# A change to a kernel

A Trainium2 kernel in raw Bass. Each change is traced through the code before it is run; then its result is given, and at the end why.

## The inputs

From the reference program:

~~~python
D_MODEL = 1024
BATCH = 1
SEQ = 1024
DEPTH = 4
DEC_BATCH = 1
DEC_SEQ = 32
PAST_LEN = 512
CHUNK = 64
N_MIXERS = 3
Q_BLOCK = 128
EPS = 1e-6
NEG = -1e30
MIX_W = D_MODEL
MEM_TOKENS = 256
MEM_HEADS = 4
MEM_HEAD_DIM = 64
MEM_W = MEM_HEADS * MEM_HEAD_DIM
BRANCH_W = MIX_W - MEM_W
GATE_W = MIX_W
A_HEADS = 12
A_HEAD_DIM = 64
A_BAND_CHUNKS = 8
A_PAST_ROWS = A_BAND_CHUNKS * CHUNK
A_REL_CLIP = 128
B_HEADS = 6
B_HEAD_DIM = 64
B_V_DIM = 2 * B_HEAD_DIM
C_HEADS = 12
C_NOPE = 64
C_ROPE = 32
C_V = 64
C_Q_LORA = 384
C_KV_LORA = 256
ROPE_BASE = 10000.0
N_A = (DEPTH + 2) // 3
N_B = (DEPTH + 1) // 3
N_C = DEPTH // 3
IN_A = 3 * A_HEADS * A_HEAD_DIM + MEM_W + GATE_W
IN_B = 2 * B_HEADS * 2 * B_HEAD_DIM + B_HEADS * B_V_DIM + MEM_W + GATE_W
IN_C = C_Q_LORA + C_KV_LORA + C_ROPE + MEM_W + GATE_W
kernel_name = "hybrid_chunk_stream_encoder_step"
~~~

The reference program's inputs, by name, type and shape:

~~~text
x_prompt: float32 [1, 1024, 1024]
x_sample: float32 [1, 32, 1024]
cache_a_k: float32 [2, 1, 512, 12, 64]
cache_a_v: float32 [2, 1, 512, 12, 64]
cache_b_k: float32 [1, 1, 512, 6, 2, 64]
cache_b_v: float32 [1, 1, 512, 6, 128]
cache_c_lat: float32 [1, 1, 512, 256]
cache_c_rope: float32 [1, 1, 512, 32]
cache_mem_k: float32 [4, 1, 256, 4, 64]
cache_mem_v: float32 [4, 1, 256, 4, 64]
mem_prompt: float32 [1, 256, 1024]
norm_g: float32 [4, 1024]
final_g: float32 [1024]
mem_norm_g: float32 [4, 1024]
w_mem_kv: float32 [4, 1024, 512]
w_out: float32 [4, 1024, 1024]
w_in_a: float32 [2, 1024, 3584]
rel_bias_a: float32 [2, 257, 12]
w_in_b: float32 [1, 1024, 3584]
lambda_b: float32 [1, 4, 64]
subln_g_b: float32 [1, 128]
w_in_c: float32 [1, 1024, 1952]
q_norm_g_c: float32 [1, 384]
kv_norm_g_c: float32 [1, 256]
w_uq_c: float32 [1, 384, 1152]
w_ukv_c: float32 [1, 256, 1536]
~~~

## The kernel

This version passes the check below. Parts that the changes do not touch are left out, as marked.

~~~python
import math
from contextlib import ExitStack
import numpy as np
import concourse.bass as bass
from concourse import mybir
F32 = mybir.dt.float32
F32R = mybir.dt.float32r
ALU = mybir.AluOpType
ACT = mybir.ActivationFunctionType
D = 1024
KT = D // 128
SEQ, DEC, PAST = 1024, 32, 512
TOK = SEQ + DEC
KEYS = TOK + PAST
MEMT = 256
CHUNK_TOK = TOK // 3
CHUNK_KEY = KEYS // 4
DEPTH, CHUNK = 4, 64
BAND = 640
EPS = 1e-6
NEG = -1e30
Q_LORA, KV_LORA, ROPE = 384, 256, 32
SCALE_64 = 64.0 ** -0.5
SCALE_C = 96.0 ** -0.5
KINDS = "ABCA"
LAM_INIT = 0.8 - 0.6 * math.exp(-0.3 * 1)
PASSES = ((0, 0), (0, 1), (1, 0))
PV_PASSES = ((0, 0), (1, 0), (0, 1))
G_NORM, G_FINAL, G_MEM, G_SUB, G_Q, G_KV = 0, 32, 40, 72, 73, 76
N_GAINS = 78
PROB = 4928
class Tile:
    def __init__(self, q0, rows, segs, bias0):
        self.q0, self.rows, self.segs, self.bias0 = q0, rows, segs, bias0
        self.width = segs[-1][1] + segs[-1][2]
class Chunk:
    def __init__(self, cells, rects, mults):
        self.cells, self.rects, self.mults = cells, rects, mults
class Unit:
    def __init__(self, job, g, tiles, chunks, q0, qn):
        self.job, self.g, self.tiles, self.chunks = job, g, tiles, chunks
        self.q0, self.qn = q0, qn
        self.size = 2 * sum(t.width for t in tiles)
        self.decoded = g == 4
class Job:
    def __init__(self, n, kind, layer, index, tile):
        self.n, self.kind, self.layer, self.index, self.tile = n, kind, layer, index, tile
        self.v_turned, self.sides = [], {}
        self.units = units_of(self)
class Side:
    def __init__(self, n, weight, k_tiles, what, a, cols, dst, job, chunk, chunks, bank):
        self.n, self.weight, self.k_tiles, self.what = n, weight, k_tiles, what
        self.a, self.cols, self.dst, self.job = a, cols, dst, job
        self.chunk, self.chunks, self.bank = chunk, chunks, bank
        self.before = None
def key_segments(first, count):
    return [(first + a, a, min(512, count - a)) for a in range(0, count, 512)]
def token_chunks(total, size):
    return [(a, min(size, total - a)) for a in range(0, total, size)]
# ... lines 60 to 78 left out
        listed = [(b, (0, 1)) for b in both] + [(b, (t,)) for t in range(2) for b in alone[t]]
# ... lines 80 to 110 left out
    kind = job.kind
# ... lines 112 to 128 left out
def units_of(job):
    out = []
    for g in (0, 1, 2, 3) if job.kind == "M" else (1, 2, 0, 3):
        tiles, spans = prompt_tiles(job.kind, g)
        out.append(Unit(job, g, tiles, prompt_chunks(job.kind, spans), 256 * g, 256))
    return out + [decoded_unit(job)]
V_TURNS = {"M": [(0, [0, 128, 256, 384], 128)]}
V_TURNS["A"] = V_TURNS["B"] = [(0, [0, 128, 256, 384], 128), (4, [512, 640, 768, 896], 128), (12, [SEQ], DEC)]
V_TURNS["C"] = V_TURNS["A"] + [(8, [TOK, TOK + 128, TOK + 256, TOK + 384], 128)]
THIRDS, QUARTERS, KEY_QUARTERS = (token_chunks(TOK, CHUNK_TOK), token_chunks(TOK, TOK // 4),
                                  token_chunks(KEYS, CHUNK_KEY))
OPERANDS = {
    "M": [("mq", KT, THIRDS)],
    "A": [("q", KT, THIRDS), ("k", KT, THIRDS), ("v", KT, THIRDS)],
    "C": [("uqe", 3, THIRDS), ("uqo", 3, QUARTERS), ("ck", 2, KEY_QUARTERS), ("cv", 2, KEY_QUARTERS)],
}
OPERANDS["B"] = OPERANDS["A"]
C_ORDER = [("uqe", 0), ("ck", 0), ("uqe", 1), ("uqe", 2), ("ck", 1), ("uqo", 0), ("uqo", 1), ("ck", 2), ("uqo", 2),
           ("ck", 3), ("uqo", 3), ("cv", 0), ("cv", 1), ("cv", 2), ("cv", 3)]
C_CONV = {1: [(0, 0)], 2: [(0, 1)], 3: [(0, 2)], 4: [(0, 3), (1, 0)], 5: [(1, 1)], 6: [(1, 2)], 7: [(1, 3)]}
LATENT_ORDER = (5, 0, 1, 2, 3, 4)
BESIDE = {"M": (0, 1, 1, 0, 0), "A": (2, 1, 3, 2, 1), "B": (2, 1, 3, 2, 1), "C": (3, 4, 3, 4, 1)}
LATE_GATES = (3, 4, 5)
AHEAD = {"M": 1, "A": 0, "B": 0, "C": 0}
OUT_ORDER = {"C": (6, 7, 0, 1, 2, 3, 4, 5), "A": (6, 0, 1, 2, 3, 4, 5, 7)}
OUT_ORDER["B"] = OUT_ORDER["A"]
OUT_EARLY = {"C": (6,), "A": (6, 0, 1, 2, 3, 4, 5)}
OUT_EARLY["B"] = OUT_EARLY["A"]
OUT_POOL = (6, 0, 1, 2, 3, 4)
OUT_PARTS = {"A": (1, 1, 1, 2, 1), "B": (0, 2, 1, 2, 1)}
class Plan:
    def __init__(self):
        self.order = []
# ... lines 162 to 174 left out
    def phase(self, name, **more):
        more["before"] = dict(turns=self.n_turns, scores=self.n_scores, unit=self.unit_done,
                              side=self.sides[-1] if self.sides else None)
        self.order.append(("phase", self.n_phases, name, more))
        self.n_phases += 1
    def weight(self, source, index, k_tiles, late=False):
        n = len(self.weights)
        self.weights.append((source, index, k_tiles, late))
        return n
    def used(self, *weights):
        for w in weights:
            if w + 2 < len(self.weights) and not self.weights[w + 2][3]:
                self.split(w + 2)
    def split(self, n):
        self.order.append(("wsplit", n))
        if n + 2 < len(self.weights) and not self.weights[n + 2][3]:
            self.order.append(("wload", n + 2))
    def job(self, kind, layer, index, tile):
        j = Job(len(self.jobs), kind, layer, index, tile)
        j.before = self.jobs[-1] if self.jobs else None
        j.stored_before = self.stored
        if kind in "AB":
# ... lines 197 to 213 left out
        return j
    def side(self, weight, k_tiles, what, a, cols, dst, job, chunk, chunks, bank):
        s = Side(len(self.sides), weight, k_tiles, what, a, cols, dst, job, chunk, chunks, bank)
        s.before, s.unit_before = self.bank_held[bank], self.unit_done
        self.bank_held[bank] = s
        self.sides.append(s)
        return s
    def operand_sides(self, job, bank_of):
        listed = [(what, kt, c, len(chunks), a, n) for what, kt, chunks in OPERANDS[job.kind]
                  for c, (a, n) in enumerate(chunks)]
        if job.kind == "C" and job.index:
            listed.sort(key=lambda x: C_ORDER.index((x[0], x[2])))
        out = []
        for what, kt, c, chunks, a, n in listed:
            s = self.side(job.operand_weights[what], kt, what, a, n, None, job, c, chunks, bank_of(len(out)))
            job.sides.setdefault(what, []).append(s)
            out.append(s)
        return out
    def out_sides(self, layer, weights):
        return [self.side(w, KT - 1, "opart", a, cols, f, layer, c, 3, 1)
                for f, w in enumerate(weights) for c, (a, cols) in enumerate(THIRDS)]
    def part(self, s, part, parts):
        self.order.append(("part", s, part, parts))
        if part == parts - 1 and s.chunk == s.chunks - 1 and s.what != "mem":
            if s.what in ("k", "v"):
                self.order.append((s.what + "store", s.job))
            self.last_side[s.weight] = s
            if s.what == "latent":
                self.latent[s.dst] = s
            self.used(s.weight)
    def scores(self, u, t):
        tile = u.tiles[t]
        n = self.n_scores
        self.n_scores += 1
        banks = (0, 1) if tile.width > 512 else (t % 2,)
        found = [self.score_bank[b] for b in banks if self.score_bank[b] is not None]
        for b in banks:
            self.score_bank[b] = n
        tile.n, tile.after, tile.at = n, max(found) if found else None, 512 * banks[0]
        self.order.append(("S", u, t))
    def times_v(self, u, c):
        if c == 0:
            u.o_before = self.bank_held[0]
            self.bank_held[0] = u
        self.order.append(("pv", u, c))
    def turn(self, u, c):
        u.chunks[c].a, u.chunks[c].p = self.n_turns, self.n_pairs
        self.n_turns += 1
        self.n_pairs += 1
        self.order.append(("turn", u, c))
    def v_turn(self, job, v):
        job.v_turned.append(self.n_turns)
        self.n_turns += 1
        self.order.append(("vt", job, v))
    def memory(self, layer, t):
        self.part(self.side(None, KT, "mem", 0, MEMT, 4 * layer + t, None, t, 4, t % 2), 0, 1)
    def sum_of_squares(self, u):
        u.sum_turn = self.n_turns
        self.sum_turns[self.n_turns] = u
        self.n_turns += 1
        self.order.append(("bsum", u))
    def stream(self, jobs, late=(), out=(), gates=()):
        order = self.order
        first = jobs[0]
# ... lines 278 to 280 left out
            if nxt.kind == "M" and j.kind != "M":
                count, ahead = (count[0] + ahead, *count[1:]), 0
            ends = [ahead + sum(count[:i + 1]) for i in range(5)]
            for u, a, n in zip(j.units, [ahead] + ends, count):
                beside[u.n] = (nxt, a, n)
        units = [u for j in jobs for u in j.units]
        for t in range(2):
            self.scores(units[0], t)
        for v in range(len(V_TURNS[first.kind])):
            self.v_turn(first, v)
        if first.kind in "AB":
            order.append(("vconv", first))
        order += [("N", units[0], 0), ("N", units[0], 1)]
        listed = []
        ahead = 2 if gates else AHEAD[jobs[1].kind]
# ... lines 296 to 338 left out
    def early_y(self, layer, tiles):
        for k in tiles:
            self.order.append(("ysplit", layer, k))
            if k < 2:
                self.order.append(("xreload", layer, k))
    def unit(self, u, prev, nxt, sides, jobs, out=()):
        order = self.order
        job, n = u.job, len(u.chunks)
# ... lines 347 to 421 left out
def course():
# ... lines 423 to 425 left out
    for layer, kind in enumerate(KINDS):
# ... lines 427 to 473 left out
    for layer, x in enumerate(layers):
        kind = x["kind"]
        memory = [p.job("M", layer, j, 6 + j) for j in range(2 if kind == "C" else 1)]
        mixers = [p.job(kind, layer, i, i) for i in range(6)]
# ... lines 478 to 500 left out
        if kind == "C":
# ... lines 502 to 510 left out
                                (3, 1): [("csum", "cq", 0), ("csum", "cq", 1), ("csquare", "cq", 2)],
                                (3, 2): [("csum", "cq", 2), ("croot", "cq")] + [("cscale", "cq", k) for k in range(3)],
                                (4, 0): [("csquare", "lat", 0)],
                                (4, 1): [("csum", "lat", 0)]}.get((t, c), [])
                if t == 5:
                    p.phase("key_rope")
            p.order += [("chalves", "cq", k) for k in range(3)]
            p.order.append(("csquare", "lat", 1))
            p.phase("latent_cache")
            for i, s in enumerate(p.operand_sides(mixers[0], lambda c: c % 2)):
                p.part(s, 0, 1)
                if i == 0:
                    p.order += [("csum", "lat", 1), ("croot", "lat")]
                if i == 2:
                    p.order += [("cscale", "lat", 0), ("cscale", "lat", 1)]
                if i == 4:
                    p.order += [("chalves", "lat", 0), ("chalves", "lat", 1)]
                if i == 10:
                    p.order += [("bprep", mixers[0]), ("conv", mixers[0], 0, [0, 1, 2, 3])]
            p.order.append(("conv", mixers[0], 1, [0, 1, 2, 3]))
            p.stream(mixers, x["out"][:2])
        else:
            p.stream(memory[:1] + mixers + memory[1:], out=x["out"][:2])
        if layer < DEPTH - 1:
            p.phase("memload", layer=layer + 1)
        first = 0 if kind == "C" else 2
# ... lines 537 to 563 left out
    def __init__(self, sem):
        self.sem, self.value, self.final, self.values = sem, 0, 0, {}
    def mark(self, *key, by=1):
        self.value += by
        self.values[key] = self.value
        return self.sem
    def upto(self, *key):
        return self.sem, self.values.get(key, 0) if not self.final else self.values[key]
    def all(self):
        return self.sem, self.final
class Counting:
    def __getattr__(self, name):
        return self
    def __call__(self, *args, **more):
        return self
def encoder(nc, x_in, mem_in, w8, wc_q, wc_kv, gains_in, lambda_in, rel_in, kcache, vcache, lat_cache,
# ... lines 580 to 583 left out
    def sbuf(name, free, dtype=F32, at=None):
        size = 4 * int(np.prod(free))
        where = place[0] if at is None else at
        if at is None:
            place[0] += -(-size // 32) * 32
        return nc.alloc_sbuf_tensor_at(name, [128, *free], dtype, offset=where)
# ... lines 590 to 598 left out
    k_sp = sbuf("k_split", [2, KEYS], F32R)
# ... lines 600 to 612 left out
    c_queries = sbuf("c_queries", [3, TOK], F32, at=place[0] + 8 * PAST)
# ... lines 614 to 644 left out
    cq_v = h_flat[:, cq_at:cq_at + 6 * TOK].rearrange("p (s k t) -> p s k t", s=2, k=3)
    ko_at = cq_at + 6 * TOK
    ko_v = h_flat[:, ko_at:ko_at + 2 * KEYS].rearrange("p (s t) -> p s t", s=2)
# ... lines 648 to 654 left out
    def halves_of_v(kind, rows, block, n):
        if kind == "B":
            return [split_v(v_flat[0:rows, 128 * (13 * x + block):128 * (13 * x + block + n)]) for x in range(2)]
        return v_hi[0:rows, block:block + n, :, 0:64], v_lo[0:rows, block:block + n]
# ... lines 659 to 663 left out
    s_ps = [ctx.enter_context(nc.psum_tensor(f"scores{i}", [128, 1024], F32)) for i in range(2)]
    t_ps = [ctx.enter_context(nc.psum_tensor(f"turned{i}", [128, 512], F32)) for i in range(2)]
    acc = [ctx.enter_context(nc.psum_tensor(f"acc{i}", [128, 512], F32)) for i in range(2)]
    pair_banks = [s_ps[i // 2][:, 512 * (i % 2):512 * (i % 2) + 512] for i in range(4)] + [t[:, :] for t in t_ps]
    signals = []
    def signal(name):
        signals.append(Signal(ctx.enter_context(nc.semaphore(name))))
        return signals[-1]
# ... lines 672 to 679 left out
    side_ready, side_read, side_turned = signal("side_ready"), signal("side_read"), signal("side_turned")
    pair_ready, pair_read = signal("pair_ready"), signal("pair_read")
    operand_hi, operand_lo = signal("operand_hi"), signal("operand_lo")
# ... lines 683 to 705 left out
    x_reloaded = [signal(f"x_reloaded{f}") for f in range(KT)]
    out_ready, out_added, x_stored = signal("out_ready"), signal("out_added"), signal("x_stored")
    memkv_stored, rotated = signal("memkv_stored"), signal("rotated")
    latcache_loaded, rope_loaded, latcache_hi, latcache_lo = (
        signal(n) for n in ("latcache_loaded", "rope_loaded", "latcache_hi", "latcache_lo"))
    keys_roped, odd_keys = signal("keys_roped"), signal("odd_keys")
    c_squared, c_summed, c_logged, c_rooted = (signal(n) for n in ("c_squared", "c_summed", "c_logged", "c_rooted"))
    c_normed, c_hi, c_lo, lat_stored = (signal(n) for n in ("c_normed", "c_hi", "c_lo", "lat_stored"))
    plan = course()
    out_tile = {w: (m["layer"], f) for t in plan.order if t[0] == "phase" and t[2] == "out"
                for m in (t[3],) for f, w in enumerate(m["weights"]) if f >= m["first"]}
    tail_weights = {w: f for t in plan.order if t[0] == "phase" and t[2] == "out"
                    for f, w in enumerate(t[3]["weights"][:t[3]["first"]])}
    pair_weights = {w: (t[3]["layer"], i) for t in plan.order if t[0] == "phase" and t[2] == "pair"
                    for i, w in enumerate(t[3]["weights"])}
    def norm_plan(what, layer):
        if what == "mem":
            return [mem_x[:, k, :] for k in range(KT)], D, [(0, MEMT)], []
        if what == "h":
            return [], D, THIRDS, [(y_sb[:, k, :], G_NORM + 8 * layer + k, h_v[:, 0, k, :], h_v[:, 1, k, :], None)
                                   for k in range(KT)]
        if what == "final":
            return [], D, THIRDS, [(y_sb[:, k, :], G_FINAL + k, None, None, y_out[k * 128:(k + 1) * 128, :])
                                   for k in range(KT)]
    def latent_steps(what):
        if what == "cq":
            return [(c_tile[k], G_Q + k, cq_v[:, 0, k, :], cq_v[:, 1, k, :]) for k in range(3)], Q_LORA
        return [(c_tile[3 + k], G_KV + k, lat_v[:, 0, k, 0:TOK], lat_v[:, 1, k, 0:TOK]) for k in range(2)], KV_LORA
    def norm_slot(n):
        return raw[n % 2][:, 0:TOK], 2
    def key_parts(job, part):
        if job.kind == "M":
            return (slice(0, 256), slice(0, 2 * MEMT)) if part == 0 else (slice(256, TOK), None)
        return (slice(0, 512), slice(0, 512)) if part == 0 else (slice(512, TOK), slice(512, KEYS))
    def splits_of(job, part):
        if job.kind == "C":
            half, quarters = TOK // 2, slice(2 * part, 2 * part + 2)
            q, k = slice(part * half, part * half + half), slice(2 * part * CHUNK_KEY, 2 * (part + 1) * CHUNK_KEY)
            ko_split = [ko_v[0:64, s, :].rearrange("p (c n) -> p c n", c=4)[:, quarters, :] for s in range(2)]
            return [(qe_raw[:, q], q_sp[:, 0, q], q_sp[:, 1, q]),
                    (raw[1][0:64, k], k_sp[0:64, 0, k], k_sp[0:64, 1, k]),
                    (qo_raw[:, part, :], qo_sp[:, 0, q], qo_sp[:, 1, q]),
                    (ko_raw[0:64, quarters, :], ko_split[0], ko_split[1])]
        q, k = key_parts(job, part)
        out = [(q_raw[:, q], q_sp[:, 0, q], q_sp[:, 1, q])]
        if k is not None:
            out.append((raw[1][:, k], k_sp[:, 0, k], k_sp[:, 1, k]))
        return out
    def moving(s):
        if s.what == "mem":
            return lambda x, k: (mem_hi, mem_lo)[x][:, k, :]
        src = cq_v if s.what in ("uqe", "uqo") else lat_v if s.what in ("ck", "cv") else h_v
        return lambda x, k: src[:, x, k, s.a:s.a + s.cols]
    def stationary(s):
        if s.what == "mem":
            return mw_hi[:, s.dst % 4, :], mw_lo[:, s.dst % 4, :]
        return w_hi[:, s.weight % 2, :], w_lo[:, s.weight % 2, :]
    def y_lo_of(layer, k):
        if KINDS[layer] != "C" and k in OUT_POOL:
            return early_y_lo.upto(layer, k)
        return y_lo.upto(layer, k)
    def stat_at(u, t):
        return 4 * (u.n % 2) + 2 * t
    def sum_square(u, t):
        at = 32 + 2 * (u.n % 4) + t
        return stat[0:u.tiles[t].rows, at:at + 1]
    def last_turn(job):
        return job.v_turned[-1]
# ... lines 774 to 779 left out
        for item in plan.order:
# ... lines 781 to 918 left out
    def scalar_program(act):
# ... lines 920 to 975 left out
        for item in plan.order:
# ... lines 977 to 994 left out
            elif name == "phase":
# ... lines 996 to 1009 left out
                elif what == "out":
                    layer = more["layer"]
                    for k in OUT_ORDER[KINDS[layer]]:
                        if k not in OUT_EARLY[KINDS[layer]]:
                            act.wait_ge(*o_read.upto(plan.gated[layer, k].n))
                            act.activation(h_v[:, 0, k, :], y_sb[:, k, :], ACT.Copy).then_inc(y_hi.mark(layer, k), 1)
            elif name == "csquare":
                _, what, k = item
                if (what, k) == ("cq", 1):
                    act.wait_ge(*k_stored.upto("rope"))
                if (what, k) == ("cq", 0):
                    act.wait_ge(*keys_roped.upto("lo"))
                if (what, k) == ("cq", 2):
                    act.wait_ge(*c_summed.upto("cq", 0))
                if what == "lat":
                    act.wait_ge(*c_summed.upto("cq", 2 - k))
                act.wait_ge(*side_read.upto(plan.latent[k if what == "cq" else 3 + k].n))
                act.activation(raw[k % 2][:, 0:TOK], latent_steps(what)[0][k][0], ACT.Square).then_inc(
                    c_squared.mark(what, k), 1)
            elif name == "croot":
# ... lines 1030 to 1032 left out
                if what == "lat":
                    act.wait_ge(*c_normed.upto("cq", 2))
                for c, (a, cols) in enumerate(THIRDS):
                    act.activation(rstd[:, a:a + cols], pair_banks[c][:, 0:cols], ACT.Ln, scale=1.0 / width,
                                   bias=eps_sb).then_inc(c_logged.mark(what, c), 1)
                act.wait_ge(*c_logged.upto(what, 2))
                act.activation(rstd, rstd, ACT.Exp, scale=-0.5).then_inc(c_rooted.mark(what), 1)
            elif name == "chalves":
                _, what, k = item
                tile, _, hi, _ = latent_steps(what)[0][k]
                act.wait_ge(*c_normed.upto(what, k))
                act.activation(hi, tile, ACT.Copy).then_inc(c_hi.mark(what, k), 1)
            elif name == "xsquare":
                f = item[1]
# ... lines 1047 to 1050 left out
            elif name == "ysplit":
# ... lines 1052 to 1055 left out
                if KINDS[layer] == "B" and k < 6:
                    act.wait_ge(*b_normed.upto(plan.gated[layer, k].n))
                act.activation(h_v[:, 0, k, :], y_sb[:, k, :], ACT.Copy).then_inc(y_hi.mark(layer, k), 1)
            elif name == "msplit":
                _, layer, t = item
                act.wait_ge(*mw_loaded[t].upto(layer))
                act.activation(mw_hi[:, t, :], mw_raw[:, t, :], ACT.Copy).then_inc(mw_hi_made.mark(layer, t), 1)
            elif name == "mnorm":
                _, layer, k = item
# ... lines 1065 to 1097 left out
                ins.then_inc(turned_hi.mark(chunk.a), 1)
            elif name == "conv":
                _, job, part, which = item
                if part == 0 and which[0] == 0:
                    if job.kind == "C" and job.index == 0:
                        act.wait_ge(*lat_stored.upto(1))
                    if job.kind == "M" and job.index == 0:
                        act.wait_ge(*memkv_stored.upto(job.layer))
                        act.wait_ge(*rstd_stored.upto("mem"))
                    if job.before is not None:
                        act.wait_ge(*scores_ready.upto(job.before.units[-1].tiles[0].n))
                    if job.kind == "M":
                        act.wait_ge(*side_read.upto(job.sides["mq"][-1].n))
# ... lines 1111 to 1116 left out
                for i in which:
                    if i == len(splits):
                        break
                    if job.kind == "C" and i == 0:
                        act.wait_ge(*side_turned.upto(job.sides["uqe"][-1].n))
                    if job.kind == "C" and i == 1:
                        act.wait_ge(*side_read.upto(job.sides["ck"][2 * part + 1].n))
                    if job.kind == "C" and i == 2:
                        act.wait_ge(*side_turned.upto(job.sides["uqo"][2 * part + 1].n))
                    x, hi, _ = splits[i]
                    act.activation(hi, x, ACT.Copy).then_inc(operand_hi.mark(job.n, part, i), 1)
            elif name == "vt":
                _, job, v = item
# ... lines 1130 to 1174 left out
    def vector_program(dve):
# ... lines 1176 to 1189 left out
        def low_half_of_y(layer, k):
            dve.wait_ge(*y_hi.upto(layer, k))
            dve.tensor_tensor(h_v[:, 1, k, :], y_sb[:, k, :], h_v[:, 0, k, :].bitcast(F32),
                              ALU.subtract).then_inc(y_lo.mark(layer, k), 1)
        def rotate(key, x, dst, tmp):
            dve.tensor_tensor(tmp[64:96], x[96:128], rope_v[96:128], ALU.mult)
            dve.tensor_tensor(dst[64:96], x[64:96], rope_v[64:96], ALU.mult).then_inc(rotated.mark(*key, 1), 1)
            dve.wait_ge(*rotated.upto(*key, 1))
            dve.tensor_tensor(dst[64:96], dst[64:96], tmp[64:96], ALU.add).then_inc(rotated.mark(*key, 2), 1)
        for item in plan.order:
            name = item[0]
            if name == "phase":
                _, ph, what, more = item
                if what == "norm":
# ... lines 1204 to 1210 left out
                    for n, (tile, g, hi, lo, store) in enumerate(steps):
# ... lines 1212 to 1219 left out
                        if kind == "h":
                            for m in [n - 1] * (n > 0) + [n] * (n == len(steps) - 1):
                                dve.wait_ge(*normed_hi.upto(ph, m))
                                dve.tensor_tensor(steps[m][3], norm_slot(m)[0], steps[m][2].bitcast(F32),
                                                  ALU.subtract).then_inc(h_lo.mark(ph, m), 1)
                elif what == "latent_cache":
                    dve.wait_ge(*side_read.upto(more["before"]["side"].n))
                    dve.wait_ge(*latcache_loaded.upto("lat"))
                    dve.wait_ge(*rope_loaded.upto("rope"))
                    dve.tensor_copy(lat_v[:, 0, :, TOK:KEYS], c_cache[:, :, :]).then_inc(latcache_hi.mark(0), 1)
                    dve.wait_ge(*keys_roped.upto("lo"))
                    for half in range(2):
                        dve.tensor_copy(ko_v[64:128, half, :], k_sp[64:128, half, :].bitcast(F32)).then_inc(
                            odd_keys.mark(half), 1)
                elif what == "key_rope":
                    dve.wait_ge(*rope_loaded.upto("rope"))
                    dve.wait_ge(*side_read.upto(more["before"]["side"].n))
                    rotate(("keys",), pairs(c_rope[:, :]), pairs(raw[1][:, 0:TOK]), pairs(raw[0][:, 0:TOK]))
                    dve.wait_ge(*rotated.upto("keys", 2))
                    for row in (64, 96):
                        dve.tensor_copy(k_sp[row:row + 32, 0, :], raw[1][64:96, :]).then_inc(keys_roped.mark("hi"), 1)
                    dve.wait_ge(*keys_roped.upto("hi"))
                    dve.tensor_tensor(k_sp[64:96, 1, :], raw[1][64:96, :], k_sp[64:96, 0, :].bitcast(F32),
                                      ALU.subtract).then_inc(keys_roped.mark("first lo"), 1)
                    dve.wait_ge(*keys_roped.upto("first lo"))
                    dve.tensor_copy(k_sp[96:128, 1, :], k_sp[64:96, 1, :].bitcast(F32)).then_inc(keys_roped.mark("lo"), 1)
                elif what == "out":
                    layer = more["layer"]
# ... lines 1248 to 1291 left out
            elif name == "wsplit" and item[1] < 2:
                n = item[1]
                dve.wait_ge(*whi_made.upto(n))
                dve.tensor_tensor(w_lo[:, n, :], w_raw[:, n, :], w_hi[:, n, :].bitcast(F32),
                                  ALU.subtract).then_inc(wlo_made.mark(n), 1)
            elif name == "msplit" and item[1] == 0:
                _, layer, t = item
                dve.wait_ge(*mw_hi_made.upto(layer, t))
                dve.tensor_tensor(mw_lo[:, t, :], mw_raw[:, t, :], mw_hi[:, t, :].bitcast(F32),
                                  ALU.subtract).then_inc(mw_lo_made.mark(layer, t), 1)
            elif name == "cscale":
                _, what, k = item
                tile, g, _, _ = latent_steps(what)[0][k]
                dve.wait_ge(*c_rooted.upto(what))
                dve.scalar_tensor_tensor(out=tile, in0=tile, scalar=gains[:, g:g + 1], in1=rstd,
                                         op0=ALU.mult, op1=ALU.mult).then_inc(c_normed.mark(what, k), 1)
            elif name == "chalves":
                _, what, k = item
                tile, _, hi, lo = latent_steps(what)[0][k]
                dve.wait_ge(*c_hi.upto(what, k))
                dve.tensor_tensor(lo, tile, hi.bitcast(F32), ALU.subtract).then_inc(c_lo.mark(what, k), 1)
            elif name == "ysplit":
                _, layer, k = item
                if KINDS[layer] == "C" or k not in OUT_POOL:
                    low_half_of_y(layer, k)
            elif name == "mnorm":
                _, layer, k = item
# ... lines 1319 to 1324 left out
                for m in ([k - 1] * (k > 0) + [k] * (k == KT - 1)) * (layer == 0):
                    dve.wait_ge(*mem_hi_made.upto(layer, m))
                    dve.tensor_tensor(mem_lo[:, m, :], mem_x[:, m, :], mem_hi[:, m, :].bitcast(F32),
                                      ALU.subtract).then_inc(mem_lo_made.mark(layer, m), 1)
            elif name == "outtile":
                _, layer, f, _ = item
# ... lines 1331 to 1444 left out
    def pool_program(pool):
# ... lines 1446 to 1448 left out
        for item in plan.order:
# ... lines 1450 to 1461 left out
            elif name == "phase":
# ... lines 1463 to 1465 left out
                elif what == "operands" and more["kind"] == "C":
                    pool.wait_ge(*normed_hi.upto(norm_key, KT - 1))
                    pool.wait_ge(*memkv_stored.upto(more["layer"]))
                    pool.memset(v_hi[:, :, :, 64:128].bitcast(F32), 1.0).then_inc(ones_set.mark("values"), 1)
                elif what == "latent_cache":
                    pool.wait_ge(*latcache_hi.upto(0))
                    pool.tensor_tensor(lat_v[:, 1, :, TOK:KEYS], c_cache[:, :, :], lat_v[:, 0, :, TOK:KEYS].bitcast(F32),
                                       ALU.subtract).then_inc(latcache_lo.mark(0), 1)
            elif name == "msplit" and item[1] > 0:
                _, layer, t = item
                pool.wait_ge(*mw_hi_made.upto(layer, t))
                pool.tensor_tensor(mw_lo[:, t, :], mw_raw[:, t, :], mw_hi[:, t, :].bitcast(F32),
                                   ALU.subtract).then_inc(mw_lo_made.mark(layer, t), 1)
            elif name == "mnorm" and item[1] > 0:
                _, layer, k = item
                pool.wait_ge(*mem_hi_made.upto(layer, k))
                pool.tensor_tensor(mem_lo[:, k, :], mem_x[:, k, :], mem_hi[:, k, :].bitcast(F32),
                                   ALU.subtract).then_inc(mem_lo_made.mark(layer, k), 1)
            elif name == "conv":
                _, job, part, which = item
                splits = splits_of(job, part)
                for i in which:
                    if i == len(splits):
                        break
                    x, hi, lo = splits[i]
                    pool.wait_ge(*operand_hi.upto(job.n, part, i))
                    pool.tensor_tensor(lo, x, hi.bitcast(F32), ALU.subtract).then_inc(operand_lo.mark(job.n, part), 1)
            elif name == "vconv":
                job = item[1]
                pool.wait_ge(*vcached_hi.upto(job.n))
                hi, lo = halves_of_v(job.kind, 128, 8, 4)
                pool.tensor_tensor(lo, cached_v, hi.bitcast(F32), ALU.subtract).then_inc(vcached_lo.mark(job.n), 1)
            elif name == "ysplit":
                _, layer, k = item
                if KINDS[layer] != "C" and k in OUT_POOL:
                    pool.wait_ge(*y_hi.upto(layer, k))
                    pool.tensor_tensor(h_v[:, 1, k, :], y_sb[:, k, :], h_v[:, 0, k, :].bitcast(F32),
                                       ALU.subtract).then_inc(early_y_lo.mark(layer, k), 1)
            elif name == "square":
                _, layer, f = item
                if 1 <= f <= 6:
                    pool.wait_ge(*squared.upto("out", layer, f))
                    pool.tensor_tensor(raw[0][:, 0:TOK], raw[0][:, 0:TOK], raw[1][:, 0:TOK],
                                       ALU.add).then_inc(out_sq_added.mark(layer, f), 1)
    def tensor_program(pe):
# ... lines 1511 to 1513 left out
        def held_free(held):
            if isinstance(held, Side) and held.what == "opart":
                pe.wait_ge(*opart_added.upto(held.n))
            elif isinstance(held, Side) and held.what == "lgate":
                pe.wait_ge(*gate_made.upto(held.n))
            elif isinstance(held, Side):
                pe.wait_ge(*(side_turned if held.what in ("uqe", "uqo") else side_read).upto(held.n))
            elif held is not None:
                pe.wait_ge(*(o_gated if held.job.kind == "C" else o_read).upto(held.n))
        def turn_free(a):
            if a in plan.sum_turns:
                pe.wait_ge(*b_logged.upto(plan.sum_turns[a].n))
            elif a >= 0:
                pe.wait_ge(*turned_lo.upto(a))
        def sums(chunks, squares, first, last):
            for c, (a, n) in enumerate(chunks):
                ins = pe.matmul(pair_banks[c][:, 0:n], ones[:, :], squares[:, a:a + n], start=first, stop=last)
            return ins
# ... lines 1532 to 1554 left out
        for item in plan.order:
# ... lines 1556 to 1561 left out
                    tiles, _, chunks, _ = norm_plan(more["what"], more.get("layer", 0))
# ... lines 1563 to 1616 left out
            elif name == "csum":
                _, what, k = item
                pe.wait_ge(*c_squared.upto(what, k))
                if k == 0:
                    pe.wait_ge(*(scores_biased.upto(scores_read, 1) if what == "cq" else c_logged.upto("cq", 2)))
                sums(THIRDS, raw[k % 2], k == 0, k == len(latent_steps(what)[0]) - 1).then_inc(c_summed.mark(what, k), 1)
            elif name == "xsquare":
                f = item[1]
# ... lines 1625 to 1629 left out
            elif name == "outsum":
# ... lines 1631 to 1634 left out
                else:
                    pe.wait_ge(*squared.upto("out", layer, 7))
                    sums(THIRDS, raw[1], False, True).then_inc(summed.mark("out", layer), 1)
            elif name == "part":
                _, s, part, parts = item
                x, w = moving(s), stationary(s)
                products = [(k, y) for y in range(3) for k in range(s.k_tiles)]
                if s.what == "opart":
                    products = [(k, y) for k in OUT_ORDER["A"][:-1] for y in range(3)]
                if part == 0:
                    if s.what == "mem":
                        if s.dst > 3 and s.chunk < 2:
                            pe.wait_ge(*out_added.upto(s.dst // 4 - 1, KT - 1, 1 + s.chunk))
                        pe.wait_ge(*mw_hi_made.upto(s.dst // 4, s.dst % 4))
                        pe.wait_ge(*mem_lo_made.upto(s.dst // 4, KT - 1))
                    elif s.chunk == 0:
                        pe.wait_ge(*whi_made.upto(s.weight))
                    held_free(s.before)
                for k, y in products[len(products) * part // parts:len(products) * (part + 1) // parts]:
                    ws, xs = PASSES[y]
                    if s.what == "uqe" and s.job.index == 0 and s.chunk == 0 and ws == 0:
                        pe.wait_ge(*(c_hi, c_lo)[xs].upto("cq", k))
                    if s.what == "ck" and s.job.index == 0 and s.chunk == 0 and y == k == 0:
                        pe.wait_ge(*c_lo.upto("lat", 1))
                        pe.wait_ge(*latcache_lo.upto(0))
                    if s.what == "opart" and s.chunk == s.dst == 0:
                        pe.wait_ge(*(y_lo_of(s.job, k) if xs else y_hi.upto(s.job, k)))
                    if k == 0 and ws == 1 and s.what == "mem":
                        pe.wait_ge(*mw_lo_made.upto(s.dst // 4, s.dst % 4))
                    elif k == products[0][0] and ws == 1 and s.chunk == 0:
                        pe.wait_ge(*wlo_made.upto(s.weight))
# ... lines 1666 to 1669 left out
            elif name == "S":
                _, u, t = item
                tile, job = u.tiles[t], u.job
                if t == 0 and u is job.units[0]:
                    if job.kind == "C" and job.index == 0:
                        pe.wait_ge(*keys_roped.upto("lo"))
                        pe.wait_ge(*odd_keys.upto(1))
                    pe.wait_ge(*pair_read.upto(job.layer, 5))
                    pe.wait_ge(*operand_lo.upto(job.n, 0))
                if t == 0 and u is job.units[1]:
                    pe.wait_ge(*operand_lo.upto(job.n, 1))
                if job.kind == "C":
                    for lane in range(2):
                        if tile.after is not None:
# ... lines 1684 to 1783 left out
def _feature_tiles(x):
    t, f = x.shape
    return x.T.reshape(f // 128, 128, t).transpose(1, 0, 2)
def _weight_tile(w, columns):
    k = w.shape[0] // 128
    return w[:, columns].reshape(k, 128, 128).transpose(1, 0, 2).reshape(128, k * 128)
# ... lines 1790 to 1795 left out
    half = ROPE // 2
# ... lines 1797 to 1806 left out
def kernel(**inputs):
# ... lines 1808 to 1818 left out
    for layer, kind in enumerate(KINDS):
# ... lines 1820 to 1861 left out
    for name in list(arrays):
        arrays[name] = np.ascontiguousarray(arrays[name])
        aps[name] = nc.dram_tensor(name, arrays[name].shape, F32, kind="ExternalInput").ap()
    for name, shape in outs.items():
        aps[name] = nc.dram_tensor(name, shape, F32, kind="ExternalOutput").ap()
    aps["x_scr"] = [nc.dram_tensor(f"x_scr{i}", (128, KT, TOK), F32, kind="Internal").ap() for i in range(DEPTH - 1)]
    aps["rstd_scr"] = nc.dram_tensor("rstd_scr", (128, MEMT), F32, kind="Internal").ap()
# ... lines 1869 to 1874 left out
    lat, rope = r["lat_out"].T, r["rope_out"].T
# ... lines 1876 to 1885 left out
~~~

## The check

Each version is built for the chip and then run in the instruction-level simulator with its race detector on. The run must end, and the outputs must be finite and agree with the reference within bounds. A version can fail by a data race, a semaphore race, a deadlock, NaN or inf, wrong values, a read of memory that it has not written, or a refusal by the build. The simulator fills memory that was never written with NaN and refuses most reads of bytes that still belong to an earlier tile.

## Change 1, to the kernel above

~~~diff
--- before.py
+++ after.py
@@ -145,6 +145,8 @@
 OPERANDS["B"] = OPERANDS["A"]
 C_ORDER = [("uqe", 0), ("ck", 0), ("uqe", 1), ("uqe", 2), ("ck", 1), ("uqo", 0), ("uqo", 1), ("ck", 2), ("uqo", 2),
            ("ck", 3), ("uqo", 3), ("cv", 0), ("cv", 1), ("cv", 2), ("cv", 3)]
+C_FIRST = [("uqe", 0), ("uqe", 1), ("uqe", 2), ("uqo", 0), ("uqo", 1), ("uqo", 2), ("uqo", 3), ("ck", 0), ("ck", 1),
+           ("cv", 0), ("cv", 1), ("ck", 2), ("cv", 2), ("ck", 3), ("cv", 3)]
 C_CONV = {1: [(0, 0)], 2: [(0, 1)], 3: [(0, 2)], 4: [(0, 3), (1, 0)], 5: [(1, 1)], 6: [(1, 2)], 7: [(1, 3)]}
 LATENT_ORDER = (5, 0, 1, 2, 3, 4)
 BESIDE = {"M": (0, 1, 1, 0, 0), "A": (2, 1, 3, 2, 1), "B": (2, 1, 3, 2, 1), "C": (3, 4, 3, 4, 1)}
@@ -221,8 +223,8 @@
     def operand_sides(self, job, bank_of):
         listed = [(what, kt, c, len(chunks), a, n) for what, kt, chunks in OPERANDS[job.kind]
                   for c, (a, n) in enumerate(chunks)]
-        if job.kind == "C" and job.index:
-            listed.sort(key=lambda x: C_ORDER.index((x[0], x[2])))
+        if job.kind == "C":
+            listed.sort(key=lambda x: (C_ORDER if job.index else C_FIRST).index((x[0], x[2])))
         out = []
         for what, kt, c, chunks, a, n in listed:
             s = self.side(job.operand_weights[what], kt, what, a, n, None, job, c, chunks, bank_of(len(out)))
@@ -284,9 +286,12 @@
             for u, a, n in zip(j.units, [ahead] + ends, count):
                 beside[u.n] = (nxt, a, n)
         units = [u for j in jobs for u in j.units]
+        if first.kind == "C":
+            self.v_turn(first, 0)
+            self.v_turn(first, 1)
         for t in range(2):
             self.scores(units[0], t)
-        for v in range(len(V_TURNS[first.kind])):
+        for v in range(2 if first.kind == "C" else 0, len(V_TURNS[first.kind])):
             self.v_turn(first, v)
         if first.kind in "AB":
             order.append(("vconv", first))
@@ -514,20 +519,21 @@
                                 (4, 1): [("csum", "lat", 0)]}.get((t, c), [])
                 if t == 5:
                     p.phase("key_rope")
-            p.order += [("chalves", "cq", k) for k in range(3)]
-            p.order.append(("csquare", "lat", 1))
+            p.order += [("cqhalves", 0), ("csquare", "lat", 1), ("cqhalves", 1), ("cqhalves", 2)]
             p.phase("latent_cache")
-            for i, s in enumerate(p.operand_sides(mixers[0], lambda c: c % 2)):
+            first_sides = p.operand_sides(mixers[0], lambda c: c % 2)
+            p.order.append(("bprep", mixers[0]))
+            then = {("uqe", 0): [("csum", "lat", 1), ("croot", "lat")],
+                    ("uqe", 2): [("cscale", "lat", 0)],
+                    ("uqo", 0): [("cscale", "lat", 1)],
+                    ("uqo", 1): [("chalves", "lat", 0), ("chalves", "lat", 1)],
+                    ("uqo", 3): [("oddkeys",), ("conv", mixers[0], 0, [0]), ("conv", mixers[0], 0, [2])],
+                    ("ck", 1): [("conv", mixers[0], 0, [1])],
+                    ("cv", 0): [("conv", mixers[0], 0, [3])],
+                    ("cv", 3): [("conv", mixers[0], 1, [0, 1, 2, 3])]}
+            for s in first_sides:
                 p.part(s, 0, 1)
-                if i == 0:
-                    p.order += [("csum", "lat", 1), ("croot", "lat")]
-                if i == 2:
-                    p.order += [("cscale", "lat", 0), ("cscale", "lat", 1)]
-                if i == 4:
-                    p.order += [("chalves", "lat", 0), ("chalves", "lat", 1)]
-                if i == 10:
-                    p.order += [("bprep", mixers[0]), ("conv", mixers[0], 0, [0, 1, 2, 3])]
-            p.order.append(("conv", mixers[0], 1, [0, 1, 2, 3]))
+                p.order += then.get((s.what, s.chunk), [])
             p.stream(mixers, x["out"][:2])
         else:
             p.stream(memory[:1] + mixers + memory[1:], out=x["out"][:2])
@@ -709,6 +715,8 @@
     latcache_loaded, rope_loaded, latcache_hi, latcache_lo = (
         signal(n) for n in ("latcache_loaded", "rope_loaded", "latcache_hi", "latcache_lo"))
     keys_roped, odd_keys = signal("keys_roped"), signal("odd_keys")
+    cq_hi, cq_lo, cq_rest_lo = signal("cq_hi"), signal("cq_lo"), signal("cq_rest_lo")
+    lat_first_lo, first_keys_lo = signal("lat_first_lo"), signal("first_keys_lo")
     c_squared, c_summed, c_logged, c_rooted = (signal(n) for n in ("c_squared", "c_summed", "c_logged", "c_rooted"))
     c_normed, c_hi, c_lo, lat_stored = (signal(n) for n in ("c_normed", "c_hi", "c_lo", "lat_stored"))
     plan = course()
@@ -1037,6 +1045,10 @@
                                    bias=eps_sb).then_inc(c_logged.mark(what, c), 1)
                 act.wait_ge(*c_logged.upto(what, 2))
                 act.activation(rstd, rstd, ACT.Exp, scale=-0.5).then_inc(c_rooted.mark(what), 1)
+            elif name == "cqhalves":
+                a, n = THIRDS[item[1]]
+                act.wait_ge(*c_normed.upto("cq", 2))
+                act.activation(cq_v[:, 0, :, a:a + n], c_queries[:, :, a:a + n], ACT.Copy).then_inc(cq_hi.mark(item[1]), 1)
             elif name == "chalves":
                 _, what, k = item
                 tile, _, hi, _ = latent_steps(what)[0][k]
@@ -1227,10 +1239,6 @@
                     dve.wait_ge(*latcache_loaded.upto("lat"))
                     dve.wait_ge(*rope_loaded.upto("rope"))
                     dve.tensor_copy(lat_v[:, 0, :, TOK:KEYS], c_cache[:, :, :]).then_inc(latcache_hi.mark(0), 1)
-                    dve.wait_ge(*keys_roped.upto("lo"))
-                    for half in range(2):
-                        dve.tensor_copy(ko_v[64:128, half, :], k_sp[64:128, half, :].bitcast(F32)).then_inc(
-                            odd_keys.mark(half), 1)
                 elif what == "key_rope":
                     dve.wait_ge(*rope_loaded.upto("rope"))
                     dve.wait_ge(*side_read.upto(more["before"]["side"].n))
@@ -1305,11 +1313,27 @@
                 dve.wait_ge(*c_rooted.upto(what))
                 dve.scalar_tensor_tensor(out=tile, in0=tile, scalar=gains[:, g:g + 1], in1=rstd,
                                          op0=ALU.mult, op1=ALU.mult).then_inc(c_normed.mark(what, k), 1)
-            elif name == "chalves":
-                _, what, k = item
-                tile, _, hi, lo = latent_steps(what)[0][k]
-                dve.wait_ge(*c_hi.upto(what, k))
-                dve.tensor_tensor(lo, tile, hi.bitcast(F32), ALU.subtract).then_inc(c_lo.mark(what, k), 1)
+            elif name == "oddkeys":
+                dve.wait_ge(*keys_roped.upto("lo"))
+                for half in range(2):
+                    dve.tensor_copy(ko_v[64:128, half, :], k_sp[64:128, half, :].bitcast(F32)).then_inc(
+                        odd_keys.mark(half), 1)
+            elif name == "cqhalves" and item[1] == 0:
+                a, n = THIRDS[0]
+                dve.wait_ge(*cq_hi.upto(0))
+                dve.tensor_tensor(cq_v[:, 1, :, a:a + n], c_queries[:, :, a:a + n], cq_v[:, 0, :, a:a + n].bitcast(F32),
+                                  ALU.subtract).then_inc(cq_lo.mark(0), 1)
+            elif name == "chalves" and item[2] == 1:
+                tile, _, hi, lo = latent_steps("lat")[0][1]
+                dve.wait_ge(*c_hi.upto("lat", 1))
+                dve.tensor_tensor(lo, tile, hi.bitcast(F32), ALU.subtract).then_inc(c_lo.mark("lat", 1), 1)
+            elif name == "conv" and item[1].kind == "C" and item[1].index == item[2] == 0:
+                _, job, part, which = item
+                for i in which:
+                    if i % 2:
+                        x, hi, lo = splits_of(job, part)[i]
+                        dve.wait_ge(*operand_hi.upto(job.n, part, i))
+                        dve.tensor_tensor(lo, x, hi.bitcast(F32), ALU.subtract).then_inc(first_keys_lo.mark(i), 1)
             elif name == "ysplit":
                 _, layer, k = item
                 if KINDS[layer] == "C" or k not in OUT_POOL:
@@ -1487,9 +1511,20 @@
                 for i in which:
                     if i == len(splits):
                         break
+                    if job.kind == "C" and job.index == part == 0 and i % 2:
+                        continue
                     x, hi, lo = splits[i]
                     pool.wait_ge(*operand_hi.upto(job.n, part, i))
                     pool.tensor_tensor(lo, x, hi.bitcast(F32), ALU.subtract).then_inc(operand_lo.mark(job.n, part), 1)
+            elif name == "cqhalves" and item[1] > 0:
+                a, n = THIRDS[item[1]]
+                pool.wait_ge(*cq_hi.upto(item[1]))
+                pool.tensor_tensor(cq_v[:, 1, :, a:a + n], c_queries[:, :, a:a + n], cq_v[:, 0, :, a:a + n].bitcast(F32),
+                                   ALU.subtract).then_inc(cq_rest_lo.mark(item[1]), 1)
+            elif name == "chalves" and item[2] == 0:
+                tile, _, hi, lo = latent_steps("lat")[0][0]
+                pool.wait_ge(*c_hi.upto("lat", 0))
+                pool.tensor_tensor(lo, tile, hi.bitcast(F32), ALU.subtract).then_inc(lat_first_lo.mark(0), 1)
             elif name == "vconv":
                 job = item[1]
                 pool.wait_ge(*vcached_hi.upto(job.n))
@@ -1639,6 +1674,9 @@
                 _, s, part, parts = item
                 x, w = moving(s), stationary(s)
                 products = [(k, y) for y in range(3) for k in range(s.k_tiles)]
+                new_halves = s.what in ("uqe", "ck") and s.job.index == 0
+                if new_halves:
+                    products = [(k, y) for y in (0, 2, 1) for k in range(s.k_tiles)]
                 if s.what == "opart":
                     products = [(k, y) for k in OUT_ORDER["A"][:-1] for y in range(3)]
                 if part == 0:
@@ -1652,11 +1690,20 @@
                     held_free(s.before)
                 for k, y in products[len(products) * part // parts:len(products) * (part + 1) // parts]:
                     ws, xs = PASSES[y]
-                    if s.what == "uqe" and s.job.index == 0 and s.chunk == 0 and ws == 0:
-                        pe.wait_ge(*(c_hi, c_lo)[xs].upto("cq", k))
-                    if s.what == "ck" and s.job.index == 0 and s.chunk == 0 and y == k == 0:
-                        pe.wait_ge(*c_lo.upto("lat", 1))
-                        pe.wait_ge(*latcache_lo.upto(0))
+                    if new_halves and s.what == "uqe" and k == 0:
+                        if y == 0:
+                            pe.wait_ge(*cq_hi.upto(s.chunk))
+                        if y == 1 and s.chunk == 0:
+                            pe.wait_ge(*cq_lo.upto(0))
+                        elif y == 1:
+                            pe.wait_ge(*cq_rest_lo.upto(s.chunk))
+                    if new_halves and s.what == "ck" and s.chunk == 0 and k == 0:
+                        if y == 0:
+                            pe.wait_ge(*c_hi.upto("lat", 1))
+                        if y == 1:
+                            pe.wait_ge(*lat_first_lo.upto(0))
+                            pe.wait_ge(*c_lo.upto("lat", 1))
+                            pe.wait_ge(*latcache_lo.upto(0))
                     if s.what == "opart" and s.chunk == s.dst == 0:
                         pe.wait_ge(*(y_lo_of(s.job, k) if xs else y_hi.upto(s.job, k)))
                     if k == 0 and ws == 1 and s.what == "mem":
@@ -1674,6 +1721,7 @@
                     if job.kind == "C" and job.index == 0:
                         pe.wait_ge(*keys_roped.upto("lo"))
                         pe.wait_ge(*odd_keys.upto(1))
+                        pe.wait_ge(*first_keys_lo.upto(3))
                     pe.wait_ge(*pair_read.upto(job.layer, 5))
                     pe.wait_ge(*operand_lo.upto(job.n, 0))
                 if t == 0 and u is job.units[1]:
~~~

### Trace

1. The diff, in order.
   - `C_FIRST` is added, and `operand_sides` sorts C job 0 by it.
   - `stream`: for C, `v_turn` 0 and 1 move ahead of the two `scores`.
   - `course`: `cqhalves` replaces `chalves cq`, `bprep` moves ahead of the sides, and a `then` table places the latent steps, `oddkeys` and split `conv` items.
   - Five semaphores: `cq_hi`, `cq_lo`, `cq_rest_lo`, `lat_first_lo`, `first_keys_lo`.
   - Scalar: `cqhalves` writes `cq_v[:,0]` by token thirds.
   - Vector: odd-key copies move; low halves of third 0, of latent tile 1 and of keys (splits 1 and 3) are made here.
   - Pool: skips those key splits; makes thirds 1 and 2 and latent tile 0.
   - Tensor: pass order 0, 2, 1 for `uqe` and `ck` of job 0, new waits, and a `first_keys_lo` wait at the first S.

2. Sort. The old job 0 was unsorted: uqe0-2, uqo0-3, ck0-3, cv0-3, 15 sides. `C_FIRST` lists the same 15 pairs and keeps positions 0 to 8. Position 9 becomes cv0, then cv1, ck2, cv2, ck3, cv3. No `index()` lookup can miss. Banks still alternate 0, 1. `held_free(s.before)` follows `bank_held`, which is set in the new creation order, and `part` runs in that order. The last chunk of each weight is still last among its own sides, so `used` fires properly. Weight slots: ck and cv now interleave, so both must be resident. They use `weight % 2`, and the later C jobs already interleave uqo with ck. Weight numbering is in left-out lines. Slot n+2 is split only through `used`, after the last chunk, so cv is split when the weight two before it finishes. With consecutive numbers that is uqo's end, before cv0.

3. Pass order. `(k, y) for y in (0, 2, 1)` gives weight and input halves (0,0), (1,0), (0,1). The first product is (0,0). Does the hidden start flag name y==2 as the end? The matmul line is left out, but `opart` starts at k=6 and ends at k=5 through the same code, so its flags cannot name fixed k values and likely follow the list. The `wlo_made` wait fires at k=0, y=2, chunk 0, with ws=1, before the first low-weight read.

4. Query halves. THIRDS are (0,352), (352,352), (704,352). For uqe chunk c the high half of all three k tiles comes from `cq_hi.mark(c)`, values 1, 2, 3, one increment each. The low half comes from `cq_lo` (Vector, value 1) for c=0 and `cq_rest_lo` (Pool, 1 and 2) for c=1, 2. Each wait precedes that chunk's reads. uqo chunk 0 is columns 0 to 263 and chunk 3 ends at 1055. It has no wait, but it follows uqe2 on the tensor queue, after all three thirds were waited for. The writes wait on `c_normed("cq", 2)`, third on one queue, so all three tiles are scaled.

5. Latent halves. ck0 at y=0 waits `c_hi("lat", 1)`. Tile 0's high half is earlier on the same semaphore from the same engine, so the count covers both. ck0 reads columns 0 to 391, outside the cache part at 1056. The low pass waits `lat_first_lo`, `c_lo("lat", 1)` and `latcache_lo`. The last follows `latcache_hi`, so ck2 (784 to 1175) and everything later, cv0 included, is covered.

6. Can the removed `c_lo.mark("cq", k)` break a count? `upto` raises on a missing key in the final pass. The printed users for cq were the tensor waits, now gone. Left-out sync lines might name one, which cannot be settled here.

7. Key splits, job 0 part 0. Scalar converts i=0 and i=2 after uqo3, waiting for uqe2 and uqo1 turned. It converts i=1 after ck1, with `side_read` of `ck[1]` (columns 0 to 783), and i=3 after cv0, later on its queue. Vector waits `operand_hi(n,0,1)`, then `(n,0,3)`, and marks 1 and 2. Pool marks `operand_lo(n,0)` twice. `operand_hi` stays on one engine in item order 0, 2, 1, 3, and values are stored per key. The first S waits for `operand_lo` and `first_keys_lo.upto(3)` = 2, so all four pairs are ready. Part 1 stays with Pool.

8. Who else used `operand_lo(n,0)` as proof that `raw[1]` was consumed? Job 1's ck evacuation overwrites `raw[1]`. With `AHEAD["C"]` zero its sides should come after S of job 0, whose tensor wait carries `first_keys_lo` into `side_ready`. The placement lines are left out, but the scores are printed first in `stream`.

9. Odd keys. `ko_v[64:128]` is written after `keys_roped("lo")`, and its former guard, `side_read` of the last latent side, is earlier on the Vector queue in `latent_cache`. The first S still waits `odd_keys.upto(1)`. Rows 0 to 63 are other partitions, written by the conv.

10. Earlier conv and aliasing. Conv 0 now precedes ck. Scalar waits `lat_stored.upto(1)`, which hints that a latent tile shares bytes with a split buffer. If so, do the Pool and Vector reads of that tile for the low half finish before Scalar writes `q_sp`? Other printed waits in between are `scores_ready` of the job before and `side_turned` of uqe2, which precede those reads. Formerly the conv came behind ck, whose tensor wait carried `c_lo`. The `c_tile` layout and six lines of the conv branch are left out, so this stays a possibility and not a finding.

11. Early turns. vt 0 and 1 write the two `t_ps` banks ahead of the `pair_read(layer, 5)` wait at S, and `pair_banks[4]` and `[5]` are those banks. The memory jobs of the layer are created first and their first S waits for the same value. Their scores precede the latent phase, as the `scores_biased` wait of `csum` suggests, so the tensor queue has already passed it. All cv sides precede the stream. The vt branch is left out.

12. Deadlock. Scalar at conv 0 waits for uqe2 and uqo1 turned and for the store, none of which needs a later Scalar item in the printed lines. Vector at conv [1] waits for Scalar's preceding ck1 items. `bprep` moves earlier; its body is left out. The Pool order cqhalves, latcache, chalves, conv matches its producers' order.

13. Legality. The new operands are SBUF fp32 subtracts and copies with up to three dimensions, partitions from dim 0, and Pool touches no PSUM. No SBUF space is added.

14. Weighing. Every printed new read has a wait on its writer. The riskiest new access is the key low half made on Vector and read by the first scores, closed by `pe.wait_ge(*first_keys_lo.upto(3))`. The residual risk is a race over latent tiles sharing split storage, in step 10, which no printed line establishes. The forecast is a pass, with a data race as the alternative.

Verdict before the run: it passes the check (chance of passing: 62 in 100).

### Result

The version failed with a data race.

~~~text
RaceCondition: Single-core race (core 0)
WRITE(q_split_54) without proper synchronization with prior op READ(c_latents_57) which is Pool instruction #231, but this WRITE is only synchronized with Pool instructions through #230.
Prior Instruction I-12020 :  PL TensorTensor wait:S[c_hi]>=1 out=[dt.float32r@h_split_49_set+3136:[[16896, 128], [1, 1056]]] in=[dt.float32@c_latents_57_set:[[2112, 128], [1, 1056]], dt.float32@h_split_49_set:[[16896, 128], [1, 1056]]] op=AluOpType.subtract  update:S[lat_first_lo]++1
Current Instruction I-3806 : ACT Activation wait:S[side_turned]>=3 out=[dt.float32r@q_split_54_set:[[2112, 128], [1, 528]]] in=[dt.float32@q_even_raw_92_set:[[1056, 128], [1, 528]], 0, 1, 0] func=ActivationFunctionType.Copy  update:S[operand_hi]++1
~~~

## Trying a fix

Step 10 found this: Activation I-3806 (conv split 0, `side_turned` >= 3) writes `q_split_54` over `c_latents_57`, still read by Pool #231, I-12020; Scalar is ordered only through #230. Both rows are 2112 elements. A repair must cover Vector's tile 1 read before Pool's low-half write too.

~~~diff
--- before.py
+++ after.py
@@ -1114,4 +1114,6 @@
                     if job.kind == "C" and job.index == 0:
                         act.wait_ge(*lat_stored.upto(1))
+                        act.wait_ge(*lat_first_lo.upto(0))
+                        act.wait_ge(*c_lo.upto("lat", 1))
                     if job.kind == "M" and job.index == 0:
                         act.wait_ge(*memkv_stored.upto(job.layer))
~~~

Scalar now starts the first C conversion after both low-half reads of the latents, and Pool's write of `q_sp[:, 1]` inherits Vector's read through `operand_hi`. Both counts are 1, and their producers need only the earlier `chalves` items of Scalar, so no cycle is visible. The Pool wait also covers its cache subtract. No space is added. A later race from the interleaved `ck` and `cv` sides or the early turns remains possible. Chance of passing: 77 in 100.

The patched version passed the check.

The pass confirms that Pool's read needed a wait; the `c_lo` line was not tested alone, and the patched version was not run on a chip. It cures the fault and keeps the change, giving up overlap between Scalar's split 0 write and Vector's tile 1 read. The addresses of the latents and of `q_sp` are left out. If they start together, as the equal rows suggest, Vector's tile 1 read meets only Pool's write of `q_sp[:, 1]`, and the `c_lo` wait could stand in Pool's conv. "need only the earlier `chalves` items of Scalar" is false: on its queue, Pool first waits for Vector's `latcache_hi`.

## Why change 1 failed

The rule comes from the message: a write must be ordered after an earlier read of the same bytes. Before the change all of conv part 0 stood after ck3. Its printed i=0 wait names only uqe, so the protection was likely Scalar's part in reading ck sides, which is left out.

The overview page of the Trainium skill says engines run independently unless a semaphore joins them, so a chip could form wrong latent low halves.

The trace in hindsight. Step 10 went wrong only in its weight. It asked the right question and found the printed waits too early, then filed the result as "a possibility and not a finding". The printed `act.wait_ge(*lat_stored.upto(1))` already points to the conv overwriting latent bytes, since the conv's own inputs need no latent store. The store, whose lines are left out, is by its name a reader of the scaled tile, as the low-half subtraction is, and the store's completion says nothing of the subtraction.

Step 10 also credited the old order to the tensor wait at ck. That is likely right but not proved by the printed lines: the wait reaches Scalar only if Scalar waits for a ck side before i=0.

Step 14's "Every printed new read has a wait on its writer" tests one direction only, and the fault lies in a write after a read. Step 14 therefore also picked the wrong access as the riskiest, the key low half, whose wait was in place.

To carry over. When a conversion is moved ahead of sides whose evacuation used to order it, or a reader is handed to another engine, list every reader of the storage it overwrites.
